# A change to a kernel

A Trainium2 kernel in raw Bass. Each change is traced through the code before it is run; then its result is given, and at the end why.

## The inputs

From the reference program:

~~~python
D_MODEL = 1024
BATCH = 1
SEQ = 256
DEPTH = 2
MEM_LEN = 256
HEAD_DIM = 64
ROPE_THETA = 10000.0
NORM_EPS = 1e-6
BLOCK = 128
SWA_HEADS = 8
SWA_KV_HEADS = 2
SWA_WINDOW = 128
MLA_HEADS = 8
MLA_Q_RANK = 384
MLA_KV_RANK = 256
MLA_NOPE_DIM = 64
MLA_ROPE_DIM = 32
MLA_V_DIM = 64
A_Q = SWA_HEADS * HEAD_DIM
A_KV = SWA_KV_HEADS * HEAD_DIM
EVEN_IN = A_Q + 2 * A_KV + MLA_Q_RANK + MLA_KV_RANK + MLA_ROPE_DIM
EVEN_SPLITS = [A_Q, A_Q + A_KV, A_Q + 2 * A_KV, A_Q + 2 * A_KV + MLA_Q_RANK,
               A_Q + 2 * A_KV + MLA_Q_RANK + MLA_KV_RANK]
EVEN_OUT = SWA_HEADS * HEAD_DIM + MLA_HEADS * MLA_V_DIM
DIL_HEADS = D_MODEL // HEAD_DIM
DIL_PATTERNS = ((128, 1), (512, 4), (2048, 16))
X_HEADS = 4
X_HEAD_DIM = 128
FFN_HIDDEN = -(-8 * D_MODEL // (3 * 256)) * 256
GRID_W = 64
CTX_LEN = 256
EPS = 1e-6
POOL_WINDOWS = (2, 4, 8, 16)
POOL_GROUPS = 4
POOL_GROUP_DIM = D_MODEL // 16
POOL_WIDTH = POOL_GROUPS * POOL_GROUP_DIM
SGU_CHUNK = 128
SGU_HEADS = 4
NA_KH = 8
def setup_inputs(seed=0):
    out = dict(first_inputs(seed))
    for name, value in second_inputs(seed + 1).items():
        if name != "x":
            out[name + "_2"] = value
    return out
def setup_inputs(seed=0):
    import zlib
    import numpy as np
    out = dict(_drawn_inputs(seed))
    spreads = {}
    factors = {'l0_mix_norm': 8.0,
     'l0_sinks': 7.463,
     'l0_q_norm': 8.0,
     'l0_kv_norm': 8.0,
     'l0_x_norm': 8.0,
     'l0_mem_norm': 8.0,
     'l0_ffn_norm': 6.231,
     'l1_mix_norm': 8.0,
     'l1_x_norm': 8.0,
     'l1_mem_norm': 8.0,
     'l1_ffn_norm': 6.571,
     'ctx_2': 21.48,
     'pool_scale_2': 2.708,
     'na_rpb_2': 7.528,
     'c_ctx_2': 8.0}
    for name, (base, spread) in spreads.items():
        noise = np.random.default_rng([zlib.crc32(name.encode()), seed]).standard_normal(out[name].shape)
        drawn = base * np.exp(spread * noise) if base else spread * noise
        out[name] = jnp.asarray(drawn.astype(out[name].dtype))
    for name, factor in factors.items():
        out[name] = (out[name] * factor).astype(out[name].dtype)
    return out
~~~

## The kernel

This version passes the check below. Parts that the changes do not touch are left out, as marked.

~~~python
from contextlib import ExitStack
import numpy as np
import concourse.bass as bass
from concourse import mybir
F32 = mybir.dt.float32
F32R = mybir.dt.float32r
I32 = mybir.dt.int32
ACT = mybir.ActivationFunctionType
ALU = mybir.AluOpType
AX = mybir.AxisListType
P = 128
D = 1024
KD = D // P
S = 256
# ... lines 15 to 108 left out
def build(nc, A, out):
    vcol = vec_columns()
    ctx = ExitStack()
    with ctx:
# ... lines 113 to 121 left out
        WL = sb("w_low", [P, NSPLIT, SLOT], F32R)
        WK = sb("work", [P, 6400])
# ... lines 124 to 146 left out
        SKEW = nc.dram_tensor("skew", [2, 120, 64, 127], F32, kind="Internal").ap()
        def const(name, rows=P):
            lo, hi = CONST_COLS[name]
            return CST[0:rows, lo:hi]
        ident, ones = const("ident"), const("ones")
        row_of_two = [bass.AP(tensor=ident.tensor, offset=ident.offset + e, ap=[[ident.ap[0][0], 2], [0, 64]])
                      for e in range(2)]
        def view(t, base, shape, p0=0, p1=P):
            n = 1
            for x in t.shape[1:]:
                n *= x
            dims, step = [], 1
            for k in reversed(shape):
                dims.insert(0, [step, k])
                step *= k
            assert base + step <= n
            return bass.AP(tensor=t[:].tensor, offset=p0 * n + base, ap=[[n, p1 - p0]] + dims)
        TMP = view(PT, 2 * BANK, (2, BANK))
        OTHER = [view(PT, BANK * i, (2, S)) for i in range(2)]
        def wk(base, *shape, **kw):
            return view(WK, base, shape, **kw)
        class Pair:
            def __init__(self, high, low):
                self.high, self.low = high, low
            def tokens(self, lo, hi):
                return Pair(self.high[:, :, lo:hi], self.low[:, :, lo:hi])
            def tiles(self, lo, hi):
                return Pair(self.high[:, lo:hi, :], self.low[:, lo:hi, :])
        class Rows:
            def __init__(self, first, rest, n):
                self.first, self.rest, self.n = first, rest, n
            def __getitem__(self, at):
                p, k, c = at
                return self.first[p, k, c] if k < self.n else self.rest[p, k, c]
        def merged(T):
            n = 2048 // T
            a = hr(2048, n, T)
            return Pair(Rows(a.high, AT[:, 0], n), Rows(a.low, AT[:, 1], n))
        def hr(base, tiles, T):
            return Pair(view(HR, base, (tiles, T)), view(HR, 4096 + base, (tiles, T)))
        at_pair = Pair(AT[:, 0], AT[:, 1])
        nat = [wk(2048 * i, NB, D) for i in range(3)]
        raw_vec = wk(6144, 2, P)
        memt = view(BIAS, 2048, (KD, S))
        memn = view(BIAS, 0, (KD, S))
        q_t = lambda tiles, T: wk(0, tiles, T)
        k_t = lambda tiles, T: wk(2048, tiles, T)
        swa_k = wk(1024, 2, S)
        va = wk(1536, NB, P)
        kr = wk(1792, 1, S, p0=64, p1=96)
        kr_turned = wk(3328, 1, S, p0=64, p1=96)
        cq = wk(2048, 3, S)
        ckv = wk(2816, 2, S)
        sq_cq, sq_ckv = wk(3328, 3, S), view(BIAS, 2048, (2, S))
        mv = wk(2048, NB, 512)
        mq = wk(4352, MLA_H, S)
        mk = view(BIAS, 2048, (MLA_H, S))
        v_dil = wk(4096, NB, D)
        v_x = wk(3072, NB, 512)
        v_na = wk(4096, 2 * NB, 512)
        sq1 = wk(4352, KD, S)
        sq_x = view(BIAS, 0, (KD, S))
        sq2 = wk(0, KD, 2 * S)
        sq_ctx, sq_row = wk(0, KD, S), wk(1024, KD, S)
        sq_last = view(SM, 0, (KD, S))
        sq_half = (wk(0, KD, S), sq_last)
        pn = wk(0, 4, S)
        u_t = lambda T: wk(1024, 2, T)
        vs = wk(2048, 4, S)
        pool_a = wk(3072, NB, 4, S)
        po = wk(5120, 2, 2 * S)
        y_t = lambda T: wk(0, KD, T)
        out_nat, out_gain = wk(0, NB, D), wk(2048, D)
        OUT_T = ((PSS[0], PSO), (PSS[1], PST))
        lines = wk(0, 2, 127, p1=120)
        def vectors(q):
            return 2 if q < 4 else 1
        def mod_sum(q, s):
            if q == 0:
                return wk((4 + s) * D, D)
            if q == 1:
                return view(MASK, 0, (D,)) if s else view(ROPE, 0, (D,))
            return wk(D * (q - 2), D) if s else (view(ROPE, 0, (D,)) if q % 2 == 0 else wk(2 * D, D))
        sgu_b = PT[0:2, 0, 0, 0:S]
        sgu_rows = bass.AP(tensor=sgu_b.tensor, offset=sgu_b.offset,
                           ap=[list(sgu_b.ap[0]), [P, 2], [0, NB], [1, P]])
        sgu_t = view(MASK, 0, (4, P))
        raw_sgu = view(MASK, 512, (4, P))
        wpool = view(MASK, 1024, (2, P))
        ot = hr(0, 8, S)
        cqn, ckvn = hr(2048, 3, S), hr(2816, 2, S)
        ot_na = lambda T: hr(0, 4, T)
        pot = lambda T: hr(2048, 2, T)
        sot = lambda T: hr(3072, 2, T)
        hidden = lambda c, T: hr(2048 * (c % 2), 2048 // T, T)
        order = []
        def kp(w):
            return w.rearrange("(k p) n -> p k n", p=P)
        def part(src, base, n, at=0):
            return (base, n, at, src)
        def unit(*parts, words=SLOT, split=True):
            order.append((split, words, parts))
        def full(w, cols=256):
            kt = w.shape[0] // P
            for c in range(0, w.shape[1], cols):
                unit(part(kp(w)[:, :, c:c + cols], 0, cols), words=kt * cols)
        mod_units = [(0, c) for c in range(0, 4 * D, 256)]
        mod_used, ahead = [], []
        def modulation(n):
            for l, c in mod_units[len(mod_used):len(mod_used) + n]:
                unit(part(kp(A["w_mod_2"][l])[:, :, c:c + 256], 0, 256), split=False)
                mod_used.append(1)
        MODS = 8
        late_mods, EARLY = [], 16
        def beside(l, t):
            return l == 0 and 4 <= t < 4 + EARLY
        def late_modulation():
            at = len(late_mods)
            if at < EARLY + 16:
                q, j, n = at // 8, at % 8, 1
            else:
                q, j, n = 4 + (at - EARLY - 16) // 4, 2 * ((at - EARLY - 16) % 4), 2
            l, c = (0, q + 4) if q < 2 else (1, q - 2)
            unit(part(kp(A["w_mod_2"][l])[:, j:j + n, D * c:D * c + D], 0, D), words=n * D, split=False)
            late_mods.append((q, j, n))
            ahead.append(len(order) - 1)
# ... lines 273 to 280 left out
        w = kp(A["l0_w_in"])
# ... lines 282 to 288 left out
        unit(part(kp(A["l0_w_uq"])[:, :, 0:576], 0, 576), words=3 * 576)
        unit(part(kp(A["l0_w_uq"])[:, :, 576:768], 0, 192), words=3 * 192)
        unit(part(kp(A["l0_w_ukv"]), 0, 1024))
        for l in range(2):
            n = f"l{l}_"
            if l:
                full(A["l1_w_qkv"])
            modulation(MODS)
            full(A[n + "w_out"])
            w = kp(A[n + "w_xkv"])
            for c in (0, 256, 512):
                unit(part(w[:, :, c:c + 256], 0, 256))
            full(A[n + "w_xq"])
            unit(part(w[:, :, 768:1024], 0, 256))
            full(A[n + "w_xo"], 512)
            for kind, c in ffn_turns:
                first, tiles = FFN_CHUNKS[c]
                if kind == "in":
                    for m in range(first, first + tiles, 2):
                        for name in ("w_gate", "w_up"):
                            unit(part(kp(A[n + name])[:, :, P * m:P * m + 256], 0, 256))
                else:
                    for m in range(0, D, 256):
                        unit(part(kp(A[n + "w_down"])[:, first:first + tiles, m:m + 256], 0, 256), words=tiles * 256)
        BR = (("w_pool_out_2", 2), ("w_sgu_out_2", 2), ("w_attn_out_2", 4))
        for l in range(2):
            T = 2 * S if l == 0 else S
            w = kp(A["w_in_2"][l])
# ... lines 317 to 320 left out
            for b, (name, kt) in enumerate(BR):
                for m in range(0, D, P):
                    unit(part(w[:, :, 2304 + b * D + m:2304 + b * D + m + P], 0, P),
                         part(kp(A[name][l])[:, :, m:m + P], 8 * P, P), words=(8 + kt) * P)
                    if beside(l, KD * b + m // P):
                        late_modulation()
            full(A["w_o_2"][l])
            tiles = 2048 // T
            for kind, c in ffn2_turns(T):
                if kind == "in":
                    for m in range(P * tiles * c, P * tiles * (c + 1), 256):
                        unit(part(kp(A["w_ff1_2"][l])[:, :, m:m + 256], 0, 256))
                        if l == 0:
                            late_modulation()
                else:
                    cols = SLOT // tiles
                    for m in range(0, D, cols):
                        unit(part(kp(A["w_ff2_2"][l])[:, tiles * c:tiles * (c + 1), m:m + cols], 0, cols))
# ... lines 339 to 366 left out
        pieces, raw_at, landed, after, arrivals = {}, {}, {}, {}, []
# ... lines 368 to 382 left out
        split_pieces = []
        for u in split_ids:
            split_pieces.append((split_pieces[-1] if split_pieces else 0) + len(pieces[u]))
# ... lines 386 to 446 left out
        w_low = sem("w_low_done")
# ... lines 448 to 458 left out
        sq_done = sem("sq_done")
# ... lines 460 to 481 left out
        skew_w = sem("skew_w")
# ... lines 483 to 487 left out
        pad_zero = sem("pad_zero")
# ... lines 489 to 495 left out
        ffn_split, bias_split, tables_free = [], [], []
# ... lines 497 to 543 left out
        def _(pe):
# ... lines 545 to 550 left out
            def take(kt, n, base=0):
# ... lines 552 to 555 left out
                pe.wait_ge(w_low, split_pieces[s])
# ... lines 557 to 920 left out
            for l in range(2):
# ... lines 922 to 1012 left out
                ffn_split.append(st["split"])
# ... lines 1014 to 1016 left out
                for kind, c in ffn_turns:
# ... lines 1018 to 1029 left out
                    else:
                        need(done[c])
                        if l and (kind, c) == ffn_turns[-2]:
                            mean_square(sq_ctx, KD, S)
# ... lines 1034 to 1039 left out
            for l in range(2):
                T = 2 * S if l == 0 else S
                blocks = list(range(T // P))
                if l == 0:
# ... lines 1044 to 1046 left out
                    mean_square(sq_row, KD, S)
# ... lines 1048 to 1142 left out
                            assert not order[st["unit"]][0]
                            st["unit"] += 1
                        if l == 0 and t in early_rows:
                            late_rows(early_rows.index(t))
                        if l == 0 and t - 1 in early_rows:
                            late_columns(early_rows.index(t - 1))
                base = st["store"]
                st["store"] += KD
                if l:
                    side_by_side(4, merged(T), ready=lambda k: base + k + 1)
                else:
                    project(4, merged(T), T, ready=lambda k: base + k + 1)
                mean_square(sq2 if T == 2 * S else sq1, KD, T, busy=5)
                keep_busy(12 if T == 2 * S else 8, PSO)
                spread(T)
                keep_busy(24 if T == 2 * S else 14, PSO)
                ready = by_tile(T)
                tiles = 2048 // T
                done = {}
                if l == 0:
                    tables_free.append(st["split"] + 8)
                pe.wait_ge(max_done, st["task"])
                def step():
                    if l == 0:
                        assert not order[st["unit"]][0]
                        st["unit"] += 1
                        st["steps"] += 1
                        late_step(st["steps"])
                for kind, c in ffn2_turns(T):
                    if kind == "in":
                        for m in range(tiles // 2):
                            if l:
                                side_by_side(1, at_pair, ready=ready)
                            else:
                                project(1, at_pair, T, ready=ready)
                            ready = None
                            step()
                        st["store"] += tiles * T // BANK
                        done[c] = st["store"]
                    else:
                        need(done[c])
                        cols = SLOT // tiles
                        last = l == 1 and (kind, c) == ffn2_turns(T)[-1]
                        if l == 0 and (kind, c) == ffn2_turns(T)[-1]:
                            last_product(hidden(c, T), step)
                            continue
                        for m in range(D // cols):
                            if l:
                                side_by_side(1, hidden(c, T), kt=tiles)
                            else:
                                project(1, hidden(c, T), T, m=cols // P, kt=tiles)
                            step()
                            if last and m:
                                turn_out(m - 1, st["acc"] - 3)
                        if last:
                            turn_out(3, st["acc"] - 1)
            assert st["unit"] == len(order)
        @block.gpsimd
        def _(pool):
            st = {"phase": 0, "rot": 0, "task": 0, "acc": 0, "swaps": 0}
# ... lines 1203 to 1219 stand in the diff
                for g, r in zip(rotated[name] if name else raw, raw):
                    if name:
                        pool.wait_ge(acc_full, g + 1)
                    else:
                        n = st["swaps"]
                        st["swaps"] += 1
                        pool.wait_ge(exchanged[n % 2], 64 * (n // 2 + 1))
                    nc.gpsimd.tensor_tensor(r, r, cosv(r), ALU.mult).then_inc(rot_done, 1)
                    st["rot"] += 1
                    pool.wait_ge(rot_done, st["rot"])
            def attention(tasks, lead=None):
                slots, first = prob_slots(tasks), st["task"]
                for n, t in enumerate(tasks):
                    if n == 2 and lead is not None:
                        lead()
                    pool.wait_ge(inv_done, first + n + 1)
                    p = slots[n % len(slots)][:, 0:t["first"]]
# ... lines 1237 to 1244 stand in the diff
                                      ap=[[126, 64], [15 * 64 * 127, NA_H], [1, 64]])
                        dst = BIAS[64 * (r % 2):64 * (r % 2) + 64, r // 2, :, 64 * i:64 * i + 64]
                        pool.dma_start(dst, src).then_inc(bias_in, 16)
                pool.wait_ge(bias_in, 16 * 16 * (l + 1))
                win = const("window")
                for i in range(NB * NA_H):
                    pool.wait_ge(w_low, split_pieces[bias_split[l] + i])
                    row = BIAS[:, i // NA_H, i % NA_H, :]
                    nc.gpsimd.tensor_tensor(row, row, win, ALU.add).then_inc(bias_done, 1)
            pool.wait_ge(sin_done, 1)
# ... lines 1255 to 1261 stand in the diff
            pool.wait_ge(o_full, st["task"])
            for l in range(2):
                if l:
# ... lines 1265 to 1270 stand in the diff
        def _(act):
            st = {"phase": 0, "chain": 0, "acc": 0, "task": 0, "sig": 0, "split": 0, "store": 0, "res": [], "lot": 0,
                  "pair": 0, "roots": 0, "swaps": 0, "steps": EARLY}
            go = lambda: fence(act, st)
            for done, src, dst in (
                    (ident_in, A["consts"][:, 0:P], CST[:, 0:P]),
                    (first_in, A["vec_a"], raw_vec[0:117, 0, :]), (first_in, A["vec_b"], raw_vec[0:116, 1, :]),
                    (first_in, A["consts"][:, P:NFIRST], CST[:, P:NFIRST]),
                    (const_in, bass.AP(tensor=A["positions"].tensor, offset=0, ap=[[0, P], [1, S]]),
                     SM[:, 2, 0:S].bitcast(I32)),
                    (const_in, A["consts"][:, NFIRST:NCONST], CST[:, NFIRST:NCONST])):
                act.dma_start(dst, src).then_inc(done, 16)
            def bank():
                g = st["acc"]
                st["acc"] += 1
                act.wait_ge(acc_full, g + 1)
                return PSACC[g % 4], acc_free[g % 4]
            def split_piece(s, n):
                u = split_ids[s]
                w0, nw, _ = pieces[u][n]
                act.wait_ge(w_full[landed[u, n][0]], landed[u, n][1])
                r = raw_at[u, n]
                nc.scalar.activation(WH[:, s % NSPLIT, w0:w0 + nw], RAW[:, r:r + nw], ACT.Copy).then_inc(w_high, 1)
            def split(n=1):
                for _ in range(n):
                    s = st["split"]
                    if s >= len(split_ids):
                        return
                    st["split"] += 1
                    u = split_ids[s]
                    if s >= NSPLIT:
                        act.wait_ge(*split_free[s - NSPLIT])
                    for n in range(len(pieces[u])):
                        split_piece(s, n)
            def copy_out(dst, src=lambda b: b[:, 0:BANK], scale=1.0):
                b, free = bank()
                nc.scalar.activation(dst, src(b), ACT.Copy, scale=scale).then_inc(free, 1)
            def second_halves(dst):
                for j in range(2):
                    b, free = bank()
                    nc.scalar.activation(dst[:, S * j:S * j + S], b[:, S:2 * S], ACT.Copy).then_inc(relu_done, 1)
            def exchange(raw, g):
                n = st["swaps"]
                st["swaps"] += 1
                act.wait_ge(acc_free[g % 4], g // 4 + 1)
                if n > 1:
                    act.wait_ge(rope_done, 16 + n - 1)
                dst = OTHER[n % 2]
                for lo in range(4):
                    to = slice(64 * (lo // 2) + lo % 2, 64 * (lo // 2) + 64, 2)
                    of = slice(64 * (lo // 2) + (lo % 2 ^ 1), 64 * (lo // 2) + 64, 2)
                    act.dma_start(dst[to], raw[of]).then_inc(exchanged[n % 2], 16)
            def residual(n):
                st["res"] = list(range(st["acc"], st["acc"] + n))
                st["acc"] += n
            def squares(src, sq, nt, T, res=False):
                nc.scalar.activation(SCRATCH[:, st["roots"] % 11:st["roots"] % 11 + 1], EPSC[:], ACT.Sqrt)
                st["roots"] += 1
                for k in range(nt):
# ... lines 1330 to 1473 left out
            act.wait_ge(pad_zero, 2)
# ... lines 1475 to 1485 left out
            for l in range(2):
# ... lines 1487 to 1580 left out
                def vx_lead(i):
                    copy_out(v_x[:, :, S * i:S * i + S], shape2)
                    split()
                vx_lead(0)
                for i in range(2):
                    copy_out(q_t(4, S)[:, 2 * i:2 * i + 2, :], shape2, 128 ** -0.5)
                    split()
                attention(x_tasks, lead=lambda: vx_lead(1))
                gained_highs(2, vcol[f"l{l}_ffn_norm"])
                split()
                for kind, c in ffn_turns:
                    tiles = FFN_CHUNKS[c][1]
                    if kind == "in":
                        for m in range(0, tiles, 2):
                            i = st["sig"] % 2
                            second_halves(SM[:, i, :])
                            if m == c == 0:
                                root(KD, S)
                                split()
                            split()
                            st["sig"] += 1
                            act.wait_ge(gate_scaled, st["sig"])
                            nc.scalar.activation(SM[:, i, :], SM[:, i, :], ACT.Silu).then_inc(gated, 1)
                            act.wait_ge(stored, st["store"] - 1)
                            second_halves(TMP[:, st["store"] % 2, :])
                            if m or c:
                                split()
                            highs([hidden(c, S).tiles(m, m + 2)])
                    elif (kind, c) == ffn_turns[-1]:
                        act.wait_ge(gain_done, 3)
                        if l:
                            residual_squares(4, sq_row, S, gain=ROOTED)
                        else:
                            gained_highs(4, vcol["l1_mix_norm"], n=8)
                    elif l and (kind, c) == ffn_turns[-2]:
                        nc.scalar.activation(SCRATCH[:, st["roots"] % 11:st["roots"] % 11 + 1], EPSC[:], ACT.Sqrt)
                        st["roots"] += 1
                        root(KD, S, at=S)
                        st["acc"] += 4
                        split(2)
                        for i in range(2):
                            shifted_highs(0, 0, S, mem_chunks()[i:i + 1], 1, 2 * i)
                            split()
                        shifted_highs(0, 0, S, mem_chunks()[2:4], 1, 4)
                    elif l and (kind, c) == ffn_turns[2]:
                        st["acc"] += 8
                        split(2)
                        for k in range(KD):
                            nc.scalar.activation(sq_ctx[:, k, :], XC[:, k, S:2 * S], ACT.Square).then_inc(sq_done, 1)
                        split(2)
                    else:
                        st["acc"] += 8
                        split(4)
            split()
            for l in range(2):
                T = 2 * S if l == 0 else S
                if l == 0:
                    copy_out(pn[:, 2:4, :], shape2)
                    root(KD, S, bias=EPS2)
                    shifted_highs(0, 0, S)
# ... lines 1641 to 1646 stand in the diff
                split()
                if l == 0:
                    root(KD, S, at=P)
                copy_out(sgu_t, shape(4))
                nb = T // P
                act.wait_ge(bn_done, 4 if l == 0 else 6)
                nc.scalar.activation(BN[:, 0:nb, 8], BN[:, 0:nb, 7], ACT.Sqrt, bias=EPSC[:]).then_inc(ln_root, 1)
                for m in banks(2, T):
                    copy_out(u_t(T)[:, m[0]:m[-1] + 1, :], shape(len(m)))
                if l:
                    root(KD, S, at=S)
                split()
                for s in range(T // S):
                    copy_out(po[:, :, S * s:S * s + S], shape2)
                for s in range(T // S):
                    g = st["acc"]
                    st["acc"] += 1
                    highs([pot(T).tokens(S * s, S * s + S)], ready=(acc_free[g % 4], g // 4 + 1))
                if l:
                    shifted_highs(1, 0, S, mem_chunks()[0:2], 1, 0)
                for s in range(T // S):
                    g = st["acc"]
                    st["acc"] += 1
                    highs([sot(T).tokens(S * s, S * s + S)], ready=(acc_free[g % 4], g // 4 + 1))
                if l:
                    shifted_highs(1, 0, S, mem_chunks()[2:4], 1, 4)
                for i in range(2):
                    for m in banks(2, T):
                        copy_out(q_t(4, T)[:, 2 * i + m[0]:2 * i + m[-1] + 1, :], shape(len(m)), 64 ** -0.5)
                    split()
                    exchange(na_raw(T)[i], st["acc"] - 1)
                for i in range(2):
                    for m in range(2):
                        copy_out(k_t(4, 2 * S)[:, 2 * i + m, :])
                    split()
                    exchange(na_raw(T)[2 + i], st["acc"] - 1)
                def na_lead(i):
                    for j in range(2):
                        copy_out(v_na[:, 2 * j:2 * j + 2, S * i:S * i + S], shape2)
                    split()
                na_lead(0)
                attention(na_tasks(l), lead=lambda: na_lead(1))
                for b3 in range(3):
                    for m in range(KD):
                        if l == 0 and KD * b3 + m - 1 in early_rows:
                            late_copy(early_rows.index(KD * b3 + m - 1))
                        b, free = bank()
                        i = st["sig"]
                        if b3 or m >= 2:
                            g = st["acc"] - 1 - 3
                            act.wait_ge(acc_free[g % 4], g // 4 + 1)
                        nc.scalar.activation(SM[:, i % 2, 0:T], b[:, 0:T], ACT.Sigmoid).then_inc(free, 1)
                        st["sig"] += 1
                        st["acc"] += 1
                        if b3 == 2:
                            for k in merge_turns(T)[m]:
                                merged_high(T, k)
                        split()
                residual_squares(4, sq2 if T == 2 * S else sq1, T)
                root(KD, T)
# ... lines 1707 to 1780 left out
        def _(dve):
# ... lines 1782 to 1798 left out
            def split_piece(s, n):
                u = split_ids[s]
                w0, nw, _ = pieces[u][n]
                done = split_pieces[s] - len(pieces[u]) + n + 1
                dve.wait_ge(w_high, done)
                r, c = raw_at[u, n], slice(w0, w0 + nw)
                V.tensor_tensor(WL[:, s % NSPLIT, c], RAW[:, r:r + nw], WH[:, s % NSPLIT, c].bitcast(F32),
                                ALU.subtract).then_inc(w_low, 1)
                raw_free[u, n] = (w_low, done)
# ... lines 1808 to 2167 left out
                link(V.tensor_scalar(turns, turns, MAGIC, None, ALU.subtract))
                for c in (C1, C2, C3):
                    link(V.scalar_tensor_tensor(ang, turns, -c, ang, ALU.mult, ALU.add))
                if i % 2:
                    link(V.tensor_scalar(ang, ang, float(np.pi / 2), None, ALU.add))
                link(V.tensor_scalar(ang, ang, 3.1415925, -3.1415925, ALU.min, ALU.max))
                if i == 3:
                    V.tensor_copy(STAT[:, 0, 0:1], ROPE[:, 0, 0:1]).then_inc(angles, 1)
            for k in range(KD):
                g = st["acc"] + k // 2
                dve.wait_ge(acc_free[g % 4], g // 4 + 1)
                V.tensor_tensor(sq_x[:, k, :], XC[:, k, 0:S], XC[:, k, 0:S], ALU.mult).then_inc(sq_done, 1)
            st["acc"] += 5
            for l in range(2):
                if l == 0:
                    inverted(S)
                    split_piece(0, 0)
                    spreaded()
                    norm_tiles(XC, norm_chunks(S), S, vcol["l0_mix_norm"], lead=lambda: split_piece(0, 1))
                    st["split"] += 1
                    split()
                    angle(0)
                    split()
                    angle(1)
                    split()
                    st["acc"] += 6
                    plain_norm(memt, memn, at=S)
                    split()
                    memory(0, 0, 2)
                    angle(2)
                    angle(3)
                    split()
                    memory(0, 2, 4)
                    split()
                    dve.wait_ge(masks_in, 32)
                    V.tensor_scalar(SINK[:, 1, :], SINK[:, 0, :], -1.0, None, ALU.mult)
                    st["acc"] += 8
                    rstd(S)
                    gain_tiles(cq, chunks(cqn, 3, S), S, vcol["l0_q_norm"])
                    split()
                    flush()
                    st["acc"] += 1
                    dve.wait_ge(sin_done, 1)
                    rope(swa_raw[0:1], sin64)
                    split()
                    rope(swa_raw[1:3], sin64)
                    st["acc"] += 2
                    rstd(S, S)
                    gain_tiles(ckv, chunks(ckvn, 2, S), S, vcol["l0_kv_norm"], at=S)
                    flush()
                    st["acc"] += 2 + 4
                    split()
                    attention(swa_tasks + mla_tasks, MODS,
                              lead=lambda: rope(mla_raw[0:4], sin_mla),
                              between=(key_turned, key_spread))
                    st["acc"] += 2
                else:
                    g = st["acc"]
                    st["acc"] += 1
                    split()
# ... lines 2228 to 2234 stand in the diff
                            times_row(dil_raw[i], st["acc"], 64 ** -0.5 if i < 4 else 1.0)
                        st["acc"] += 1
                        split()
                        if i > 1:
                            rope(dil_raw[i - 2:i - 1], sin64)
                        if 2 <= i < 6:
                            memory(1, i - 2, i - 1)
                    attention(dil_tasks, MODS)
                    st["acc"] += 2
                for m in banks(8, S):
                    if m[0]:
                        residual_sums(m, None)
                    else:
                        residual_bank(m, None, S)
                    split()
                st["acc"] += 1
                split()
                norm(XC, norm_chunks(S), S, vcol[f"l{l}_x_norm"], halfway=split)
                split(2)
                attention(x_tasks, both=True)
                st["acc"] += 3 + 2
                gain = vcol[f"l{l}_ffn_norm"]
                for m in banks(8, S):
                    residual_bank(m, None, S)
                    if m[0]:
                        gained_low([m[0] - 2, m[0] - 1], gain)
                    if m[0] == 2:
                        split()
                gained_low([KD - 2, KD - 1], gain)
                split()
                for kind, c in ffn_turns:
                    tiles = FFN_CHUNKS[c][1]
                    if kind == "in":
                        for m in range(0, tiles, 2):
                            raw_gate = SM[:, st["sig"] % 2, :]
                            gate = raw_gate.rearrange("p (a n) -> p a n", a=2)
                            st["sig"] += 1
                            first_halves(raw_gate)
                            if m == c == 0:
                                inverted(S)
                                split()
                                rooted_row()
                            V.tensor_tensor(gate, gate, RROW2, ALU.mult).then_inc(gate_scaled, 1)
                            split()
                            dve.wait_ge(gated, st["sig"])
                            link(V.tensor_tensor(gate, gate, RROW2, ALU.mult))
                            i = room()
                            d = hidden(c, S).tiles(m, m + 2)
                            up = TMP[:, i % 2, :]
                            first_halves(up)
                            V.tensor_tensor(up, raw_gate, up, ALU.mult).then_inc(val_done, 1)
                            pending.append((i, d, None))
                            if m or c:
                                split()
                            flush()
                    else:
                        early = l == 1 and (kind, c) == ffn_turns[-2]
                        if early:
                            inverted(S, S)
# ... lines 2294 to 2446 left out
                                V.tensor_tensor(TMP[:, i % 2, :], SM[:, st["sig"] % 2, :], b[:], ALU.mult)\
                                    .then_inc(free, 1)
                                st["sig"] += 1
                                late_op()
                                pending.append((i, hidden(c, T).tiles(m + n[0], m + n[-1] + 1), None))
                                flush()
                            split()
                    else:
                        if l == 0 and (kind, c) == ffn2_turns(T)[-1]:
                            mod_gain(1, 0)
                        nu = D * tiles // SLOT
                        nbk = 8 * T // BANK
                        last = l == 1 and (kind, c) == ffn2_turns(T)[-1]
                        if l == 0 and (kind, c) == ffn2_turns(T)[-1]:
                            singles = single_chunks()
                            for i in range(4):
                                residual_half(2 * i, 48 * l + 40, 0)
                                late_op()
                            late_known(6)
                            residual_half(0, 48 * l + 40, 1)
                            inverted(S)
                            spreaded()
                            mod_tiles(1, 0, singles[0:2], S, hold=True)
                            residual_half(2, 48 * l + 40, 1)
                            mod_tiles(1, 0, singles[2:3], S, k=2, hold=True)
                            split()
                            mod_tiles(1, 0, singles[3:8], S, k=3)
                            split()
                            residual_half(4, 48 * l + 40, 1)
                            late_known(7)
                            residual_half(6, 48 * l + 40, 1)
                            continue
                        for i in range(nu):
                            for m in banks(8, T)[i * nbk // nu:(i + 1) * nbk // nu]:
                                if l:
                                    residual_sums(m, 48 * l + 40)
                                else:
                                    residual_bank(m, 48 * l + 40, T)
                                    if m[0] % 2 == 0:
                                        late_op()
                            if i < nu - 1 or (kind, c) != ffn2_turns(T)[-1]:
                                split()
                            if last and i:
                                final_tiles(i - 1)
                        if last:
                            final_tiles(3)
            dve.wait_ge(fin_sq, 8)
            V.tensor_reduce(RCOL, STAT[:, 0:2, 0:4], AX.X, ALU.add).then_inc(fin_root, 1)
            dve.wait_ge(fin_root, 2)
            V.reciprocal(RCOL, RCOL).then_inc(fin_root, 1)
            dve.wait_ge(fin_root, 3)
            for j in range(2):
                y = out_nat[:, 0, BANK * j:BANK * j + BANK]
                if j == 0:
                    dve.wait_ge(fin_y, 8)
                V.tensor_scalar(y, y, RCOL[:, 0:1], None, ALU.mult).then_inc(fin_half, 1)
            assert st["split"] == len(split_ids)
        @block.sync
        def _(sp):
            def rows(name):
# ... lines 2507 to 2513 stand in the diff
                    sp.dma_start(wpool[lo:lo + 64, g // 2, lo:lo + 64], A["w_pool_2"][l, g]).then_inc(b2_in, 16)
                sp.dma_start(sgu_b.rearrange("e (i p) -> e i p", i=2),
                             A["sgu_b_2"][l].rearrange("(i e) p -> e i p", e=2)).then_inc(b2_in, 16)
                sp.dma_start(pool_a, A["pool_m"].rearrange("p (b g t) -> p b g t", b=NB, g=4)).then_inc(b2_in, 16)
            sp.dma_start(nat[0], rows("x")).then_inc(x_in, 16)
            for at, i in enumerate(landing):
                for l in range(2):
                    if i == split_ids[tables_free[l] + 6]:
                        small_tables(l)
                if at == NSPLIT:
                    sp.dma_start(nat[1], rows("mem")).then_inc(mem_in, 16)
                    sp.dma_start(nat[2], rows("ctx_2")).then_inc(ctx_in, 16)
                    sp.dma_start(MASK[:], A["masks"]).then_inc(masks_in, 16)
                    sp.dma_start(SINK[:, 0, :], bass.AP(tensor=A["l0_sinks"].tensor, offset=0, ap=[[0, P], [1, SWA_H]]))\
                        .then_inc(masks_in, 16)
                for n, (_, words, parts) in enumerate(pieces[i]):
                    last = {}
                    for p in after[i, n]:
                        done, value = raw_free[p]
                        last[done] = max(last.get(done, 0), value)
                    for done, value in last.items():
                        sp.wait_ge(done, value)
                    r, full = raw_at[i, n], w_full[landed[i, n][0]]
                    for width, col, src in parts:
                        piece = RAW[:, r:r + words].rearrange("p (k n) -> p k n", n=width)
                        sp.dma_start(piece[:, :, col:col + src.shape[2]], src).then_inc(full, 16)
            first = [r for v, r in VEC_A]
            row = sum(first[:[v for v, r in VEC_A].index("final_g_2")])
            sp.dma_start(out_gain, bass.AP(tensor=A["vec_a"].tensor, offset=row * P, ap=[[0, P], [1, D]]))\
                .then_inc(gain_in, 16)
            for j in range(2):
                sp.wait_ge(fin_half, j + 1)
                sp.dma_start(out[0, 0:P, BANK * j:BANK * j + BANK], out_nat[:, 0, BANK * j:BANK * j + BANK])\
                    .then_inc(out_sem2, 16)
            sp.wait_ge(out_sem2, 32)
_DIRECT = ["x", "mem", "positions", "l0_w_in", "l0_sinks", "l0_w_uq", "l0_w_ukv", "l0_w_out", "l0_w_xq", "l0_w_xkv",
           "l0_w_xo", "l0_w_gate", "l0_w_up", "l0_w_down", "l1_w_qkv", "l1_w_out", "l1_w_xq", "l1_w_xkv", "l1_w_xo",
           "l1_w_gate", "l1_w_up", "l1_w_down", "ctx_2", "w_mod_2", "w_in_2", "w_pool_2", "sgu_w_2", "sgu_b_2",
           "na_rpb_2", "w_pool_out_2", "w_sgu_out_2", "w_attn_out_2", "w_o_2", "w_ff1_2", "w_ff2_2"]
def kernel(**inputs):
    import concourse.bacc as _bacc
    from concourse.bass_utils import run_bass_kernel_spmd as _run
    nc = _bacc.Bacc("TRN2", target_bir_lowering=False, num_devices=1)
    host = {name: np.ascontiguousarray(inputs[name]) for name in _DIRECT}
    for name, vecs in (("vec_a", VEC_A), ("vec_b", VEC_B)):
        host[name] = np.concatenate([np.asarray(inputs[v]).reshape(-1, P) for v, _ in vecs], axis=0)
    host["consts"], host["masks"], host["pool_m"] = constants(), masks(), pool_matrices()
    arrays, args = {}, {}
    for name, a in host.items():
        arrays["in_" + name] = a
        args[name] = nc.dram_tensor("in_" + name, a.shape, mybir.dt.from_np(a.dtype), kind="ExternalInput").ap()
    out = nc.dram_tensor("out_0", (1, S, D), F32, kind="ExternalOutput").ap()
    build(nc, args, out)
    r = _run(nc, [arrays], core_ids=[0])
    return r.results[0]["out_0"]
~~~

## The check

Each version is built for the chip and then run in the instruction-level simulator with its race detector on. The run must end, and the outputs must be finite and agree with the reference within bounds. A version can fail by a data race, a semaphore race, a deadlock, NaN or inf, wrong values, a read of memory that it has not written, or a refusal by the build. The simulator fills memory that was never written with NaN and refuses most reads of bytes that still belong to an earlier tile. The race detector takes semaphore waits and drains, with what follows from them, as order. Queue order serves between TensorE's matmuls and transposes, except in the row-tile case below; on another engine it does not order a compute instruction's write after an earlier compute instruction's read, whatever the distance. It also counts as data races, when nothing orders them, two engines on one PSUM bank and 32-partition quadrant, reads included; two matmuls from different row tiles of one tiling mode into one bank and quadrant; and two Pool instructions in which different Q7 cores both read or both write the same 16 partitions, the cores being counted from each operand's start partition. A wait on an engine's compute instruction covers its earlier compute instructions. Most reads of SBUF or PSUM bytes last written under another tensor's name are refused, padding included.

## Change 1, to the kernel above

~~~diff
--- before.py
+++ after.py
@@ -1203,17 +1203,14 @@
             go = lambda: fence(pool, st)
             nc.gpsimd.memset(EPSC[:], EPS).then_inc(pad_zero, 1)
             nc.gpsimd.memset(SILC[:], 0.0).then_inc(pad_zero, 1)
-            def skew():
+            def skew(l):
                 pool.wait_ge(o_full, st["task"])
-                nc.gpsimd.memset(lines, 0.0).then_inc(pad_zero, 1)
-                pool.wait_ge(pad_zero, 3)
-                for l in range(2):
-                    pool.dma_start(lines[:, l, 48:79],
-                                   A["na_rpb_2"][l].rearrange("h r c -> (h r) c")).then_inc(skew_w, 16)
-                pool.wait_ge(skew_w, 32)
-                for i in range(16):
-                    pool.wait_ge(w_low, split_pieces[ffn_split[0] + 2 * i - 1])
-                    l, j = i // 8, i % 8
+                nc.gpsimd.memset(lines[:, l, :], 0.0).then_inc(pad_zero, 1)
+                pool.wait_ge(pad_zero, 3 + 2 * l)
+                pool.dma_start(lines[:, l, 48:79], A["na_rpb_2"][l].rearrange("h r c -> (h r) c")).then_inc(skew_w, 16)
+                pool.wait_ge(skew_w, 16 * (9 * l + 1))
+                for j in range(8):
+                    pool.wait_ge(w_low, split_pieces[ffn_split[l] + 16 * l + 4 * j - 1])
                     src = bass.AP(tensor=WK[:].tensor, offset=127 * l, ap=[[6400, 120], [0, 8], [1, 127]])
                     pool.dma_start(SKEW[l][:, 8 * j:8 * j + 8, :], src).then_inc(skew_w, 16)
             def rope(raw, cosv, name):
@@ -1237,8 +1234,7 @@
                     nc.gpsimd.tensor_scalar(p, p, STAT[:, n % len(slots), 6:7], None, ALU.mult).then_inc(p_done, 1)
                 st["task"] += len(tasks)
             def bias(l):
-                if l == 0:
-                    pool.wait_ge(skew_w, 16 * 18)
+                pool.wait_ge(skew_w, 16 * 9 * (l + 1))
                 for r in range(4):
                     for i in range(4):
                         src = bass.AP(tensor=SKEW.tensor, offset=(l * 120 + i + 7 - r) * 64 * 127 + 63,
@@ -1255,7 +1251,7 @@
             rope(swa_raw, cos64, "swa")
             attention(swa_tasks + mla_tasks, lead=lambda: rope(mla_raw, cos_mla, "mla"))
             st["task"] += X_H
-            skew()
+            skew(0)
             rope(dil_raw, cos64, "dil")
             attention(dil_tasks)
             st["task"] += X_H
@@ -1265,6 +1261,8 @@
                     pool.wait_ge(max_done, st["task"])
                 nc.gpsimd.memset(wpool, 0.0).then_inc(pad_zero, 1)
                 bias(l)
+                if l == 0:
+                    skew(1)
                 rope(na_raw(2 * S if l == 0 else S), cos_axial, None)
                 attention(na_tasks(l))
         @block.scalar
@@ -1641,6 +1639,8 @@
                     copy_out(vs[:, 2:4, :], shape2)
                     for k in range(KD):
                         nc.scalar.activation(sq_last[:, k, :], XC[:, k, 0:S], ACT.Square).then_inc(sq_done, 1)
+                if l == 0:
+                    act.wait_ge(skew_w, 16 * 18)
                 copy_out(pn[:, 0:2, :], shape2)
                 split()
                 copy_out(vs[:, 0:2, :], shape2)
@@ -2228,7 +2228,7 @@
                     inverted(S)
                     split()
                     rooted_row(column=True)
-                    dve.wait_ge(skew_w, 16 * 18)
+                    dve.wait_ge(skew_w, 16 * 9)
                     times_row(dil_raw[0], g, 64 ** -0.5)
                     for i in range(1, 10):
                         if i < 8:
@@ -2507,7 +2507,7 @@
                 return A[name][0].rearrange("(b p) d -> p b d", p=P)
             def small_tables(l):
                 sp.wait_ge(w_low, split_pieces[tables_free[l]])
-                sp.wait_ge(pad_zero, 4 + l)
+                sp.wait_ge(pad_zero, 4 + 2 * l)
                 sp.dma_start(raw_sgu, A["sgu_w_2"][l].rearrange("h p q -> p h q")).then_inc(sgu_in, 16)
                 for g in range(4):
                     lo = 64 * (g % 2)
~~~

### Trace

1. The hunks, in order.
 - Pool `skew(l)`: one layer per call. It touches `lines[:, l, :]` (WK columns 127l to 127l+126, partitions 0 to 119), SKEW[l], `pad_zero`, `skew_w`, `w_low` and `ffn_split[l]`.
 - `bias(l)`: waits `16 * 9 * (l + 1)` on `skew_w` for both layers.
 - Pool main: `skew(0)` in the old place, `skew(1)` after `bias(0)`.
 - ACT: with l == 0, `act.wait_ge(skew_w, 16 * 18)` before `copy_out(pn[:, 0:2, :], shape2)`.
 - DVE: the wait before `times_row(dil_raw[0], ...)` drops from 288 to 144.
 - SP `small_tables`: `4 + l` becomes `4 + 2 * l` on `pad_zero`.

2. `pad_zero` count. The two opening memsets give 2. `skew(0)` gives 3 and waits 3. The `wpool` memset of l = 0 gives 4, and `small_tables(0)` waits 4. `skew(1)` gives 5 and waits 3 + 2 = 5. The `wpool` memset of l = 1 gives 6, and `small_tables(1)` waits 6. All increments come from one engine, so each value has one meaning.

3. `skew_w` count. `skew(0)` issues one load (16, awaited), then eight copies, for 144. `bias(0)` waits 144 on Pool before `skew(1)` issues anything. The tenth DMA makes 160, awaited as `16 * (9 + 1)`, and eight more make 288. Could a late DMA fill in for an early one at 144? No: nothing past the ninth is issued until Pool has seen 144. The DMA guidance in the Trainium skill, that only a full count shows landed data, is met at 16, 144, 160 and 288.

4. DVE wait at 144. `dil_raw` lies in WK from column 0 and could overwrite `lines`. At 144 the eight copies out of `lines[:, 0, :]` have landed, and `lines[:, 1, :]` has not been set up yet. For layer 0 the lower value suffices.

5. Addresses and shapes. `lines[:, 1, :]` starts at column 127, and the copy uses `offset=127 * l` with row step 6400, the same bytes. The memset covers all 127 columns before the load fills 48 to 78. SKEW[1] is written before `bias(1)` reads it. `ffn_split` is filled while the PE body is traced, before Pool's body, so `ffn_split[1]` exists.

6. New position of `skew(1)`: who uses WK columns 127 to 253 then? `pool.wait_ge(o_full, st["task"])` covers tasks through the layer 1 cross attention, so `q_t` at WK 0 is finished. After that comes the layer 1 FFN. Its third turn on ACT has `nc.scalar.activation(sq_ctx[:, k, :], XC[:, k, S:2 * S], ACT.Square).then_inc(sq_done, 1)` with `sq_ctx = wk(0, KD, S)`, which is WK columns 0 to 2047 on all partitions. For k = 0 it writes columns 0 to 255, containing all of `lines[:, 1, :]`. PE reads it in `mean_square(sq_ctx, KD, S)` at `ffn_turns[-2]`.

7. What orders those two users? The only new ACT wait stands much later, before `pn[:, 0:2, :]`. In the third turn ACT prints `st["acc"] += 8`, `split(2)`, then the squares: no wait on `skew_w` or `pad_zero`. On the Pool side the memset has the `o_full` wait and whatever `bias(0)` waited for: `skew_w` at 144, `bias_in`, and `w_low` at `split_pieces[bias_split[0] + i]`, i = 0 to 15. Pool has no `sq_done` wait in these lines.

8. Could the `w_low` waits place the memset after PE's read? Take three FFN chunks, as the turn indices suggest: 22 gate and up units, 12 down units, order in, in, out, in, out, out. The squares come near unit 16 and the PE read just before unit 26. A `w_low` of split s implies PE released s - NSPLIT, so the memset is safe only if `bias_split[0] + 15` is at least about `ffn_split[1] + 26 + NSPLIT`. The append to `bias_split` is left out. The new offset `16 * l` in `ffn_split[l] + 16 * l + 4 * j - 1` starts at `ffn_split[1] + 15`, just the end of sixteen bias units counted from the FFN's start, which suggests the two splits coincide. Then the memset runs while PE is still in the second turn. ACT's squares then fall on `lines[:, 1, :]` while its eight copies are paced to `ffn_split[1] + 43`. Memset and square are write against write with nothing between them, and the copies read what ACT overwrites.

9. ACT's wait for 288: can it be met? The last copy, j = 7, needs `w_low` of split `ffn_split[1] + 16 + 28 - 1`, or +43. `w_low` comes from DVE after `w_high`, and ACT issues `w_high` in its own `split()` calls. In the FFN ACT issues 22 + 4 + 4 splits plus those of the last turn, about 34, on top of a lead bounded by NSPLIT. At the new wait the units after the FFN in use are the pool and `vs` ones, near +34 and +35.

10. The size of NSPLIT is left out, but SBUF bounds it. A slot costs 8 KiB each in WH and WL. WK 25, HR 32, XC 16, BIAS 16, AT 16, SM at least 8 and RAW at least 8 KiB leave room for roughly six slots. About 34 + 6 splits is short of the 44 needed, so ACT would wait for Pool, Pool for `w_low`, and `w_low` for ACT's next `split()`. This rests on hidden split calls, unit order and chunk sizes, so it is strongly suspected but not proved.

11. ACT copies that precede its new wait. `pn[:, 2:4, :]` is WK 512 to 1023 and `vs` starts at 2048, both clear of columns 127 to 253. `pn[:, 0:2, :]` overlaps, and the wait guards it. `sq_row` at 1024 to 3071 is also clear. Only `sq_ctx` is left unguarded.

12. Weighing. Two faults stand: the unguarded reuse of WK columns 127 to 253 by `skew(1)` and `sq_ctx`, and a likely cycle at ACT's wait for 288. The overlap comes first in the run, in the third FFN turn of layer 1, while the cycle would bite only after the FFN. The forecast is a data race between the Pool memset or its copies and ACT's squares, with a deadlock as the main alternative.

Verdict before the run: it fails with a data race (chance of passing: 10 in 100).

### Result

The version failed with a data race.

~~~text
RaceCondition: Single-core race (core 0)
WRITE(work) without proper synchronization with prior op READ(work) that updates skew_w to 176, but this WRITE only waited on skew_w >= 144. The prior op is SDMA packets on SWDGE queue 0 (qPoolDynamic) engines 0,1,2,3,4,5,6,8,9,10,11,12,13,14,15 (#26 on engine 0).
Prior Instruction I-13509 :  PL DMACopy wait:S[w_low_done]>=191 out=[dt.float32@skew_set+975360:[[8128, 120], [127, 8], [1, 127]]] in=[dt.float32@work_set+127:[[6400, 120], [0, 8], [1, 127]]] queue=qPoolDynamic mode=Copy oob_is_err=True cce_op=AluOpType.bypass single_packet=False ant_dge_precooked=False  update:S[skew_w]+=16
Current Instruction I-15036 : ACT Activation out=[dt.float32@work_set:[[6400, 128], [1, 256]]] in=[dt.float32@resid_set+256:[[4096, 128], [1, 256]], 0, 1, 0] func=ActivationFunctionType.Square  update:S[sq_done]++1
~~~

## Trying a fix

Steps 6 to 8 found it: I-13509 is the j = 0 copy (`skew_w` to 176), and I-15036 the k = 0 `sq_ctx` square, knowing only 144. ACT needs 288 there; step 9's pacing to +43 must therefore shrink too, or ACT waits on its own later splits.

~~~diff
--- before.py
+++ after.py
@@ -1211,5 +1211,5 @@
                 pool.wait_ge(skew_w, 16 * (9 * l + 1))
                 for j in range(8):
-                    pool.wait_ge(w_low, split_pieces[ffn_split[l] + 16 * l + 4 * j - 1])
+                    pool.wait_ge(w_low, split_pieces[ffn_split[l] + 16 * l + 4 * j * (1 - l) - 1])
                     src = bass.AP(tensor=WK[:].tensor, offset=127 * l, ap=[[6400, 120], [0, 8], [1, 127]])
                     pool.dma_start(SKEW[l][:, 8 * j:8 * j + 8, :], src).then_inc(skew_w, 16)
@@ -1624,4 +1624,5 @@
                         st["acc"] += 8
                         split(2)
+                        act.wait_ge(skew_w, 16 * 18)
                         for k in range(KD):
                             nc.scalar.activation(sq_ctx[:, k, :], XC[:, k, S:2 * S], ACT.Square).then_inc(sq_done, 1)
@@ -1640,6 +1641,4 @@
                     for k in range(KD):
                         nc.scalar.activation(sq_last[:, k, :], XC[:, k, 0:S], ACT.Square).then_inc(sq_done, 1)
-                if l == 0:
-                    act.wait_ge(skew_w, 16 * 18)
                 copy_out(pn[:, 0:2, :], shape2)
                 split()
~~~

At 288 every layer 1 copy has landed, so squares and the later `pn` writes are ordered after it. Layer 1 copies now all wait for the `w_low` of `ffn_split[1] + 15`, which the first copy had met by the square in the failing run, so ACT should owe Pool no further split. The risk is a cycle through left-out waits, or a limit on eight copies queued together; `bias` already queues sixteen. Chance of passing: 83 in 100.

The patched version passed the check.

The pass confirms that ACT's wait for 288 before the `sq_ctx` squares cures the race and can be met; the patched version was not run on a chip. That the pacing "must therefore shrink too" rests on left-out splits and was not run alone. The patch gives up the spread of the layer 1 copies and their overlap with the squares. A `sq_ctx` base past column 253 should avoid this clash without a wait at the squares, but `pn[:, 0:2, :]` would still need a wait for 288 before it.

## Why change 1 failed

The deciding rule comes from the message and the DMA page of the Trainium skill: a DMA's access is shown to be finished by its full semaphore count, not by a lower one.

Before the change, both layers were copied in one call, and DVE waited 288 ahead of `times_row(dil_raw[0], ...)`, before anything in layer 1 reused the columns.

On a chip nothing holds the square back either, so the bias table could take squared data.

The trace in hindsight. The forecast was right. Steps 6 and 7 decided it and hold. Step 8 rested on a left-out `bias_split` append and a guess that the splits coincide; the result confirms the copy against the square, while its memset against the square is not named. Steps 9 and 10, a possible cycle at the wait for 288, rested on hidden split calls and an estimated NSPLIT; that was not run to an end. Step 10's 16 KiB for AT looks too low: with l = 0, `project(1, at_pair, T, ready=ready)` takes eight tiles of 512 columns from each half, which makes 32 KiB and leaves room for fewer slots. The patched version does not have it: ACT's wait for 288 stands earlier, at the squares, but the last copy needs `ffn_split[1]` + 15 instead of +43.

To carry over. When part of a DMA staging job is moved later and an old wait's count is lowered to match, check every other access to the staged columns, through every view name that covers them: each earlier one must be ordered before the job's first write there, each later write after the job's last use of them, as by a wait for its full count, and each later read after the write that it reads.
